# A change to a kernel

A Trainium2 kernel in raw Bass. Each change is traced through the code before it is run; then its result is given, and at the end why.

## The inputs

From the reference program:

~~~python
D_MODEL = 1024
BATCH = 1
SEQ = 256
DEPTH = 2
N_META = 16
DEEPNORM_ALPHA = (2 * DEPTH) ** 0.25
DEEPNORM_BETA = (8 * DEPTH) ** -0.25
LN_EPS = 1e-5
RG_WIDTH = 1344
RG_BLOCKS = 8
RG_BLOCK_W = RG_WIDTH // RG_BLOCKS
RG_CONV_W = 4
RG_C = 8.0
GLA_HEADS = 4
GLA_DK = D_MODEL // 2 // GLA_HEADS
GLA_DV = D_MODEL // GLA_HEADS
GLA_QK = GLA_HEADS * GLA_DK
GLA_VD = GLA_HEADS * GLA_DV
GLA_RANK = 16
GLA_TAU = 16.0
GLA_CHUNK = 64
GLA_PAD = (-N_META) % GLA_CHUNK
D_FF = 3584
N_EXPERTS = 8
TOP_K = 2
N_REC = (DEPTH + 1) // 2
N_GLA = DEPTH // 2
DEPTH_2 = 1
CHUNK = 64
Q_BLOCK = 128
EPS = 1e-6
MLA_HEADS = 8
MLA_NOPE = 64
MLA_ROPE = 32
MLA_QK = MLA_NOPE + MLA_ROPE
MLA_V = 64
MLA_Q_LORA = 384
MLA_KV_LORA = 256
ROPE_THETA = 10000.0
DIFF_HEADS = 4
DIFF_HEAD_DIM = 64
DIFF_V = 2 * DIFF_HEAD_DIM
REL_BUCKETS = 32
REL_MAX_DIST = 128
MIX_WIDTH = MLA_HEADS * MLA_V + DIFF_HEADS * DIFF_V
IN_WIDTH = sum(IN_WIDTHS)
IN_SPLITS = np.cumsum(IN_WIDTHS)[:-1].tolist()
N_GROUPS = 4
def setup_inputs(seed=0):
    out = dict(first_inputs(seed))
    for name, value in second_inputs(seed + 1).items():
        if name != "x":
            out[name + "_2"] = value
    return out
def setup_inputs(seed=0):
    import zlib
    import numpy as np
    out = dict(_drawn_inputs(seed))
    spreads = {}
    factors = {'rg_b_gates': 8.0,
     'gla_b_gate': 3.771,
     'gla_norm_g': 8.0,
     'b_ada_2': 2.726,
     'norm1_g_2': 6.603,
     'mla_cq_g_2': 8.0,
     'mla_ckv_g_2': 8.0,
     'mla_q_g_2': 8.0,
     'mla_k_g_2': 8.0,
     'diff_q_g_2': 8.0,
     'diff_k_g_2': 8.0,
     'lambda_q1_2': 8.0,
     'lambda_k1_2': 7.549,
     'lambda_q2_2': 8.0,
     'lambda_k2_2': 5.703,
     'diff_subln_g_2': 4.345,
     'norm2_g_2': 2.77,
     'b_rg_2': 7.099,
     'b_re_2': 8.0}
    for name, (base, spread) in spreads.items():
        noise = np.random.default_rng([zlib.crc32(name.encode()), seed]).standard_normal(out[name].shape)
        drawn = base * np.exp(spread * noise) if base else spread * noise
        out[name] = __import__('jax').numpy.asarray(drawn.astype(out[name].dtype))
    for name, factor in factors.items():
        out[name] = (out[name] * factor).astype(out[name].dtype)
    return out
~~~

## The kernel

This version passes the check below. Parts that the changes do not touch are left out, as marked.

~~~python
from contextlib import ExitStack
import math
import numpy as np
import concourse.bass as bass
from concourse import mybir
F32 = mybir.dt.float32
F32R = mybir.dt.float32r
I32 = mybir.dt.int32
U32 = mybir.dt.uint32
ALU = mybir.AluOpType
ACT = mybir.ActivationFunctionType
AX = mybir.AxisListType
ALPHA = (2 * 2) ** 0.25
LN_EPS = 1e-5
RMS_EPS = 1e-6
T = 272
CW = 2048
NRAW, NSPL = 4, 3
NRING, CAP = 13, 64
# ... lines 20 to 28 left out
XTILES = [(0, 128, 16), (1, 128, 144)]
QTILES = [(0, 128, 0), (1, 128, 128)]
C_ID, C_CM, C_SM, C_AM, C_IF, C_UP, C_IO, C_END = 0, 128, 256, 528, 912, 928, 1056, 1312
# ... lines 32 to 45 left out
class Sig:
# ... lines 47 to 49 left out
    def up(self, *keys, by=1):
        self.n += by
        for key in keys:
            self.value[key] = self.n
        return by
    def label(self, key):
        self.value[key] = self.n
    def at(self, *key):
        return 1 if Sig.counting else self.value[key]
# ... lines 59 to 63 left out
        self.turn, self.back = 0, [()] * 8
    def take(self, e, *key):
        while self.back[self.turn] is None:
            self.turn = (self.turn + 1) % 8
        i = self.turn
        self.turn = (i + 1) % 8
        for sig, *mark in self.back[i]:
            e.wait_ge(sig.s, sig.at(*mark))
        self.back[i] = None
        assert not Sig.counting or key not in self.of, key
        self.of[key] = i
        return self.ps[i]
    def give(self, key, *backs):
        self.back[self.of[key]] = backs
# ... lines 78 to 88 left out
class Stream:
    def __init__(self, raw, hi, lo, pe, name=""):
        self.raw, self.hi, self.lo, self.pe, self.name = raw, hi, lo, pe, name
        self.chunks, self.split, self.index, self.stop, self.kept = [], [], {}, None, set()
    def add(self, key, rows, n, pieces, split=True, zero=False, keep=False):
# ... lines 94 to 100 left out
    def again(self):
        for sig in (*self.raw, *((self.hi, self.lo) if self.hi is not None else ())):
            sig.n = 0
def build(nc, d, out):
    ctx = ExitStack()
    sem = lambda name: ctx.enter_context(nc.semaphore(name))
    sb = lambda name, shape, dt=F32: ctx.enter_context(nc.sbuf_tensor(name, shape, dt))
    pe, act, dve, pool = (Sig(sem(f"s_{n}_done")) for n in ("pe", "act", "dve", "pool"))
# ... lines 109 to 115 stand in the diff
        right = lambda name, shape, dt=F32: own.enter_context(nc.sbuf_tensor(name, shape, dt, side="right"))
        xh = right("xh", [128, 8, T], F32R)
        xl = right("xl", [128, 8, T], F32R)
# ... lines 119 to 123 left out
    right = lambda name, shape, dt=F32: ctx.enter_context(nc.sbuf_tensor(name, shape, dt, side="right"))
# ... lines 125 to 132 left out
    rs = sb("rs", [128, 2, 32])
    rtmp = sb("rtmp", [128, 32])
# ... lines 135 to 146 left out
    idn = cst[:, C_ID:C_ID + 128]
# ... lines 148 to 155 left out
        for _ in range(n):
# ... lines 157 to 258 left out
    main.pe, main.act, main.dve, main.S, main.bank = pe, act, dve, R1, bank
    second = Main()
    second.pe, second.act, second.dve, second.S, second.bank = pe, act, dve, R2, bank
    ROUNDS1, ROUNDS2 = ("m1b", "m1c", "m1d"), ("m2b", "m2c", "m2d")
    again1, again2 = Again("m1", NRING1, plan_first, ROUNDS1), Again("m2", NRING, plan_pairs, ROUNDS2)
    at = [0]
# ... lines 265 to 329 left out
    hn = sb("hn", [128, 2, 1024])
    vg = sb("vg", [128, 8, 2])
    br = sb("br", [128, 20])
    pj = ph("pj", [128, 2, 2208])
# ... lines 334 to 346 left out
    gqk = ph("gqk", [128, 4])
# ... lines 348 to 356 left out
    w2 = dict(hh=ph("hh", [128, 2, 8, 128], F32R), hl=ph("hl", [128, 2, 8, 128], F32R), ah=ph("ah", [128, 2, 4, 128]),
# ... lines 358 to 361 left out
    g2t = lnt[:, 0:1024]
# ... lines 363 to 369 left out
    def weights(e, S, key):
        i = S.index[key]
        _, rows, n, _, s, _ = S.chunks[i]
# ... lines 373 to 377 left out
    def used(S, key):
        return ("used", S.index[key])
    def split_hi(e, S, s):
        if s >= (len(S.split) if S.stop is None else S.stop):
            return
        i = S.split[s]
        _, rows, n, _, _, _ = S.chunks[i]
        e.wait_ge(S.raw[i % NRAW].s, S.raw[i % NRAW].at(i))
        if s >= NSPL:
            e.wait_ge(S.pe.s, S.pe.at("used", S.split[s - NSPL]))
        e.activation(whi[0:rows, s % NSPL, 0:n], raw[0:rows, i % NRAW, 0:n], ACT.Copy).then_inc(S.hi.s, S.hi.up((s,)))
    def split_lo(e, S, s):
        if s >= (len(S.split) if S.stop is None else S.stop):
            return
        i = S.split[s]
        _, rows, n, _, _, _ = S.chunks[i]
        e.wait_ge(S.hi.s, S.hi.at(s))
        e.tensor_tensor(wlo[0:rows, s % NSPL, 0:n], raw[0:rows, i % NRAW, 0:n], whi[0:rows, s % NSPL, 0:n].bitcast(F32),
                        ALU.subtract).then_inc(S.lo.s, S.lo.up((s,)))
    def load_chunks(e, S, first, last):
        for i in range(first, last):
            _, rows, n, pieces, s, zero = S.chunks[i]
# ... lines 400 to 411 left out
    def pe_turn(e, key, src, tiles, nk):
        for k in range(nk):
            p = bank.take(e, key, k)
            for t, n, c in tiles:
                ins = e.transpose(p[:, c:c + n], src(t, k), idn[0:n, 0:n])
            ins.then_inc(pe.s, pe.up((key, "T", k)))
            bank.give((key, k), (dve, key, "lo", k))
    def act_turn(e, key, tiles, nk, hi, gain=None, shift=None, tmp=None):
# ... lines 420 to 439 left out
    def dve_turn(e, key, tiles, nk, hi, lo, gain=None, shift=None, tmp=None):
        c0, c1 = min(c for _, _, c in tiles), max(c + n for _, n, c in tiles)
        for k in range(nk):
            p, oh, ol = bank(key, k)[:, c0:c1], hi[:, k, c0:c1], lo[:, k, c0:c1]
            x = p
            if shift is not None:
                x = tmp[:, k % 2, 0:c1 - c0]
                if k % 2 == 0:
                    e.wait_ge(pe.s, pe.at(key, "T", k))
                    if k >= 2:
                        e.wait_ge(dve.s, dve.at(key, "lo", k - 2))
                    e.tensor_scalar(x, p, gain(k), shift(k), ALU.mult, ALU.add).then_inc(dve.s, dve.up((key, "x", k)))
            e.wait_ge(act.s, act.at(key, "hi", k))
            if shift is None and gain is not None and gain(k) is not None:
                e.scalar_tensor_tensor(ol, p, gain(k), oh.bitcast(F32), ALU.mult, ALU.subtract).then_inc(dve.s, dve.up((key, "lo", k)))
            else:
                e.tensor_tensor(ol, x, oh.bitcast(F32), ALU.subtract).then_inc(dve.s, dve.up((key, "lo", k)))
    def dve_rsqrt(e, y, x, tmp, *keys):
        e.wait_ge(dve.s, dve.n)
        e.tensor_scalar(y.bitcast(I32), x.bitcast(I32), 1, None, ALU.logical_shift_right).then_inc(dve.s, dve.up())
        e.wait_ge(dve.s, dve.n)
        e.tensor_scalar(y.bitcast(I32), y.bitcast(I32), -1.0, 1597463007.0, ALU.mult, ALU.add).then_inc(dve.s, dve.up())
        e.tensor_scalar(x, x, -0.5, None, ALU.mult).then_inc(dve.s, dve.up())
        for _ in range(3):
            e.wait_ge(dve.s, dve.n)
            e.tensor_tensor(tmp, y, y, ALU.mult).then_inc(dve.s, dve.up())
            e.wait_ge(dve.s, dve.n)
            e.tensor_tensor(tmp, tmp, x, ALU.mult).then_inc(dve.s, dve.up())
            e.wait_ge(dve.s, dve.n)
            ins = e.scalar_tensor_tensor(y, tmp, 1.5, y, ALU.add, ALU.mult)
            ins.then_inc(dve.s, dve.up())
        for key in keys:
            dve.label(key)
# ... lines 473 to 488 left out
    def act_ada(e, g):
# ... lines 490 to 492 left out
        e.activation(ada_row[g % 2], bank("ada", g)[:, 0:256], ACT.Copy).then_inc(act.s, act.up(("ada_row", g)))
    def pe_ada_columns(e, g):
        p = bank.take(e, "adac", g)
        e.wait_ge(act.s, act.at("ada_row", g))
        e.wait_ge(landed["ident"].s, landed["ident"].at("all"))
# ... lines 498 to 501 left out
    def dve_ada(e, g):
        e.wait_ge(pe.s, pe.at("adac", g))
        by = lambda a: a.rearrange("p (c i) -> p i c", i=2)
        e.tensor_tensor(by(modc[:, 8 * g:8 * g + 8]), bank("adac", g)[:, 0:8].rearrange("p (i c) -> p i c", i=2),
                        by(colA[:, 64 + 8 * g:72 + 8 * g]), ALU.add).then_inc(dve.s, dve.up(("ada_col", g)))
    def pe_meta_rows(e, p, key, parts):
        i = M.index[key]
        w = raw[0:M.chunks[i][1], i % NRAW, 0:CW].rearrange("p (i n) -> p i n", i=2)
        for a, (x, start, stop) in enumerate(parts):
            for c in range(4):
                ins = e.matmul(p[32 * c:32 * c + 32, 0:256], x, w[:, a, 256 * c:256 * c + 256], start=start, stop=stop)
        return ins
    rows = lambda t: 16 if t == 2 else 128
    def pe_last_two(e, key, acc, front, wkeys, x, meta):
        w = [[a.rearrange("p (i n) -> p i n", i=2) for a in weights(e, M, k)] for k in wkeys]
        for i, parts in enumerate(meta):
            ins = pe_meta_rows(e, front, wkeys[i], parts)
        if meta:
            ins.then_inc(pe.s, pe.up((key, "tile", 2)))
            bank.give((key, 2), (dve, key, "sum", 2))
        for t, n, cc in XTILES:
            for m in range(4):
                wh, wl = w[m // 2]
                for q in range(2):
                    o = slice(512 * q, 512 * q + 512)
                    ins = mm3(e, acc[t, q][:, :], *x(m, cc, n), wh[:, m % 2, o], wl[:, m % 2, o], False, m == 3)
            ins.then_inc(pe.s, pe.up((key, "tile", t), *(used(M, k) for k in wkeys)))
            for q in range(2):
                bank.give((key, t, q), (dve, key, "sum", t))
# ... lines 531 to 535 left out
        for i, tiles in enumerate(groups):
# ... lines 537 to 563 left out
        for t, n, _ in first:
# ... lines 565 to 588 left out
    def pool_ln(e, i, *after):
        sig = landed[f"ln{i}"]
# ... lines 591 to 596 left out
        for t, n, _ in tiles:
# ... lines 598 to 600 left out
        for t, n, _ in tiles:
            a = h[0:n, t, :]
            e.tensor_tensor(a, a, lnb[0:n, :], ALU.add).then_inc(dve.s, dve.up((key, "full")))
# ... lines 604 to 618 left out
    def pool_setup(e):
        sig = landed["vec"]
        for o, n, s in ((0, 4, d["rg_conv_w"][0]), (4, 1, d["rg_conv_b"]), (5, 2, d["rg_b_gates"][0]), (7, 1, d["rg_lambda"])):
            e.dma_start(vec[o:o + n, :], s).then_inc(sig.s, sig.up(("all",), by=16))
        sig = landed["row"]
# ... lines 624 to 683 left out
    def pe_rg_in(e, key, back):
        for j in range(6):
            wh, wl = (w.rearrange("p (k n) -> p k n", k=8) for w in weights(e, M, (key, j)))
# ... lines 687 to 715 left out
        acc = {(t, q): bank.take(e, "ln0", t, q) for t, _, _ in XTILES for q in range(2)}
        front = bank.take(e, "ln0", 2)
# ... lines 718 to 732 left out
        pe_turn_tiles(e, "x1", "ln0", TILES, 8, 6)
# ... lines 734 to 786 left out
        for _ in range(2):
# ... lines 788 to 861 left out
            e.scalar_tensor_tensor(I[:, z, :], Qt[:, z, :], 1.0, I[:, z, :], ALU.add, ALU.mult).then_inc(dve.s, dve.up(("gated", j)))
# ... lines 863 to 942 left out
        acc = {(t, q): bank.take(e, "ln1", t, q) for t, _, _ in XTILES for q in range(2)}
        front = bank.take(e, "ln1", 2)
# ... lines 945 to 1034 left out
    def pe_chan(e, key, j, first=None):
        wh, wl = (w.rearrange("p (k n) -> p k n", k=8) for w in weights(e, M, (key, j)))
# ... lines 1037 to 1043 left out
    def pe_tokm(e, key, j, tiles, n, tx=None):
        wh, wl = (w.rearrange("p (k n) -> p k n", k=8) for w in weights(e, M, (key, j)))
        for t, nt, cc in tiles:
# ... lines 1047 to 1065 left out
        wh, wl = (w.rearrange("p (k n) -> p k n", k=8) for w in weights(e, M, ("gz", 0)))
# ... lines 1067 to 1097 left out
        for t, n, cc in TILES:
# ... lines 1099 to 1104 left out
        for t, n, cc in XTILES:
# ... lines 1106 to 1125 left out
        for t, n, cc in XTILES:
# ... lines 1127 to 1140 left out
        def turn(k, t):
            if t == 0:
                p[k] = bank.take(e, "x3", k)
            return e.transpose(p[k][:, XTILES[t][2]:XTILES[t][2] + 128], on[:, t, 128 * k:128 * k + 128], idn)
# ... lines 1145 to 1153 left out
        acc = {(t, q): bank.take(e, "ln2", t, q) for t, _, _ in XTILES for q in range(2)}
# ... lines 1155 to 1177 left out
        e.activation(fl(E2), fl(lg), ACT.Exp, scale=-1.0 / 16).then_inc(act.s, act.up(("E2",)))
        e.wait_ge(dve.s, dve.at("dec2"))
        e.activation(fl(E4), fl(E4), ACT.Exp, scale=1.0 / 16).then_inc(act.s, act.up(("E4",)))
        e.activation(fl(E1), fl(lg), ACT.Exp, scale=1.0 / 16).then_inc(act.s, act.up(("E1",)))
        e.activation(fl(E3), fl(bb), ACT.Exp, scale=1.0 / 16).then_inc(act.s, act.up(("E3",)))
# ... lines 1183 to 1186 left out
        for key, tiles, dst, f in (("gv", TILES, vt, ACT.Copy), ("gr", XTILES, rt, ACT.Silu)):
# ... lines 1188 to 1267 left out
        for t, n, cc in XTILES:
# ... lines 1269 to 1326 left out
        up = cst[:, C_UP:C_UP + 128]
# ... lines 1328 to 1341 left out
        for sig in (C.pe, C.act, C.dve):
# ... lines 1343 to 1353 left out
        for i, (_, _, _, pieces, _, _) in enumerate(C.S.chunks):
# ... lines 1355 to 1364 left out
        for i, ((key, x, _, _, _, u), _, _, pieces, _, _) in enumerate(C.S.chunks):
# ... lines 1366 to 1390 left out
        key, rank, back, number, many = (srt[:, i, :] for i in range(5))
# ... lines 1392 to 1429 left out
    def pe_first(e, C, key, w, extra=None):
        bk = C.bank
# ... lines 1432 to 1460 left out
        def turn(x, gi):
            o, n = GROUPS[gi]
            for b in range(n // 512):
                p = bk.take(e, key, "turn", x, gi, b)
                e.wait_ge(C.dve.s, C.dve.at(key, "mul", x, gi, b))
                v = w["sgm"][:, b, :].rearrange("p (j q i) -> p j i q", j=2, i=2)
                for m in range(4):
                    ins = e.transpose(p[:, 128 * m:128 * m + 128], v[:, m // 2, m % 2, :], idn)
                ins.then_inc(C.pe.s, C.pe.up((key, "turn", x, gi, b)))
                bk.give((key, "turn", x, gi, b), (C.act, key, "ah", x, gi, b))
            p = bk.take(e, key, "turno", x, gi)
            e.wait_ge(C.dve.s, C.dve.at(key, "mulo", x, gi))
            v = w["sgo"][:, 0:n // 4].rearrange("p (q i) -> p i q", i=n // 512)
            for i in range(n // 512):
                ins = e.transpose(p[:, 128 * i:128 * i + 128], v[:, i, :], idn)
            ins.then_inc(C.pe.s, C.pe.up((key, "turno", x, gi)))
            bk.give((key, "turno", x, gi), (C.act, key, "aho", x, gi))
# ... lines 1478 to 1565 left out
    def act_first(e, C, key, w, extra=None):
        bk = C.bank
# ... lines 1568 to 1579 left out
        def turn(x, gi):
            o, n = GROUPS[gi]
            if x:
                e.wait_ge(C.pe.s, C.pe.at(key, "D", x - 1))
            f = o // 128
            for b in range(n // 512):
                e.wait_ge(C.pe.s, C.pe.at(key, "turn", x, gi, b))
                e.activation(w["ahm"][:, f + 4 * b:f + 4 * b + 4, :].rearrange("p k n -> p (k n)"), bk(key, "turn", x, gi, b)[:, :],
                             ACT.Copy).then_inc(C.act.s, C.act.up((key, "ah", x, gi, b)))
            m = n // 512
            e.wait_ge(C.pe.s, C.pe.at(key, "turno", x, gi))
            e.activation(w["aho"][:, f:f + 4 * m, :].rearrange("p (c i) n -> p i c n", i=m),
                         bk(key, "turno", x, gi)[:, 0:128 * m].rearrange("p (i c n) -> p i c n", i=m, c=4),
                         ACT.Copy).then_inc(C.act.s, C.act.up((key, "aho", x, gi)))
# ... lines 1594 to 1634 left out
    def dve_first(e, C, key, w, r, extra=None):
        bk = C.bank
# ... lines 1637 to 1653 left out
                        ins = e.scalar_tensor_tensor(a, a, ALPHA, bk(key, "Y", x, t, q)[:, :], ALU.mult, ALU.add)
                    else:
                        ins = e.tensor_tensor(a, a, bk(key, "Y", x, t, q)[:, :], ALU.add)
                    ins.then_inc(C.dve.s, C.dve.up((key, "out", x, t, q)))
        def up(x):
            step = 0
            for gi, (o, n) in enumerate(GROUPS):
                for nm in "gu":
                    for j in range(n // 256):
                        step += 1
                        if step == 2 and x:
                            gather_out(x - 1)
                        if extra is not None:
                            extra(e, x, step)
                e.wait_ge(C.pe.s, C.pe.at(key, "u", x, gi))
                for b in range(n // 512):
                    g = w["sgm"][:, b, :]
                    e.wait_ge(C.act.s, C.act.at(key, "silu", x, gi, b))
                    e.tensor_tensor(g, g, bk(key, "u", x, gi, b)[:, :], ALU.mult).then_inc(C.dve.s, C.dve.up((key, "mul", x, gi, b)))
                g = w["sgo"][:, 0:n // 4]
                e.wait_ge(C.act.s, C.act.at(key, "siluo", x, gi))
                e.tensor_tensor(g, g, bk(key, "uo", x, gi)[:, 0:n // 4], ALU.mult).then_inc(C.dve.s, C.dve.up((key, "mulo", x, gi)))
            choose(x + 2)
# ... lines 1677 to 1693 left out
        C = again1
# ... lines 1695 to 1712 left out
    def act_moe_parts(e, key, hh, src, ts=(0, 1)):
        for t in ts:
            e.activation(hh(t), src(t), ACT.Copy).then_inc(act.s, act.up((key, "hh", t)))
    def dve_moe_parts(e, key, hh, hl, src, ts=(0, 1)):
# ... lines 1717 to 1830 left out
        for i, (_, bk) in enumerate(STEPS):
# ... lines 1832 to 1849 left out
    def pe_pairs(e, C, key, w, extra=None):
        bk = C.bank
        Y = {(t, q): bk.take(e, key, "Y", t, q) for t in range(2) for q in range(2)}
# ... lines 1853 to 1873 left out
        def turn(x):
            p = bk.take(e, key, "turn", x)
            e.wait_ge(C.dve.s, C.dve.at(key, "mul", x))
            for i in range(4):
                ins = e.transpose(p[:, 128 * i:128 * i + 128], w["sg"][:, x % 2, :].rearrange("p (j i) -> p i j", i=4)[:, i, :], idn)
            ins.then_inc(C.pe.s, C.pe.up((key, "turn", x)))
            bk.give((key, "turn", x), (C.act, key, "ah", x))
# ... lines 1881 to 1943 left out
    def act_pairs(e, C, key, w, extra=None):
        bk = C.bank
# ... lines 1946 to 1953 left out
        def part(x, q):
# ... lines 1955 to 1957 left out
            for k in range(4 * q, 4 * q + 4):
                o = 128 * (k % 4)
                e.activation(xg[:, k, u:u + 128], bk(key, "part", x, q)[:, o:o + 128], ACT.Identity, bias=vg[:, k, 1:2],
                             scale=vg[:, k, 0:1]).then_inc(C.act.s, C.act.up((key, "part", x, q)))
        def turn(x):
            e.wait_ge(C.pe.s, C.pe.at(key, "turn", x))
            if x >= 2:
                e.wait_ge(C.pe.s, C.pe.at(key, "D", x - 2))
            e.activation(w["ah"][:, x % 2].rearrange("p k n -> p (k n)"), bk(key, "turn", x)[:, :], ACT.Copy).then_inc(
                C.act.s, C.act.up((key, "ah", x)))
        def up(x):
            for step in range(1, 5):
                if step == 1 and x + 1 < NP:
                    choose_sel(x + 1)
                if step == 2:
                    e.wait_ge(C.pe.s, C.pe.at(key, "g", x))
                    if x >= 2:
                        e.wait_ge(C.pe.s, C.pe.at(key, "turn", x - 2))
                    e.activation(w["sg"][:, x % 2, :], bk(key, "g", x)[:, :], ACT.Silu).then_inc(C.act.s, C.act.up((key, "silu", x)))
                if step in (2, 3) and x + 1 < NP:
                    part(x + 1, step - 2)
                if extra is not None:
                    extra(e, x, step)
        def down(x):
# ... lines 1982 to 1987 left out
            for q in range(2):
                e.activation(w["yh"][:, 512 * q:512 * q + 512], bk(key, "D", x, q)[:, :], ACT.Copy,
                             scale=w["gs"][:, x % 3:x % 3 + 1]).then_inc(C.act.s, C.act.up((key, "yh", x, q)))
# ... lines 1991 to 1999 left out
    def dve_pairs(e, C, key, w, r, extra=None):
        bk = C.bank
# ... lines 2002 to 2011 left out
        def up(x):
            for step in range(1, 5):
                if step == 4:
                    g = w["sg"][:, x % 2, :]
                    e.wait_ge(C.act.s, C.act.at(key, "silu", x))
                    e.wait_ge(C.pe.s, C.pe.at(key, "u", x))
                    e.tensor_tensor(g, g, bk(key, "u", x)[:, :], ALU.mult).then_inc(C.dve.s, C.dve.up((key, "mul", x)))
                if extra is not None:
                    extra(e, x, step)
            choose(x + 2)
# ... lines 2022 to 2033 left out
            down(x)
# ... lines 2035 to 2047 stand in the diff
        e.wait_ge(pool.s, pool.at("round_m2"))
# ... lines 2049 to 2054 stand in the diff
                    C.pe.label(("end",))
                elif engine == "act":
                    act_pairs(e, C, key, w2)
                    C.act.label(("end",))
# ... lines 2059 to 2064 stand in the diff
    tmpT = sq.rearrange("p (a n) -> p a n", a=2)
    src_n = lambda t, k: hn[:, t, 128 * k:128 * k + 128]
    nlam = l2[:, 2:3]
    vv = pj[:, :, 0:512]
# ... lines 2069 to 2081 left out
    od = o2[:, :, 512:1024].rearrange("p t (h n) -> p t h n", n=128)
    od2 = dk.rearrange("p t (h n) -> p t h n", n=128)
    g1t = h[:, 2, :]
    HALVES = ((0, 128), (128, 384))
# ... lines 2086 to 2092 stand in the diff
        for o, n, s in ((0, 32, d["mla_q_g_2"][:, 64:96]), (32, 32, d["mla_k_g_2"][:, 64:96]), (64, 64, d["lambda_q1_2"]),
                        (128, 64, d["lambda_k1_2"]), (192, 64, d["lambda_q2_2"]), (256, 64, d["lambda_k2_2"])):
            e.dma_start(gbr2[:, o:o + n], s.partition_broadcast(128)).then_inc(sig.s, sig.up(("all",), by=16))
        router_load(e, landed["rw2"], (d["w_rg_2"][0], 4), (d["w_re_2"][0], 16))
        sig = landed["br"]
        e.dma_start(br[:, 0:4], bcast("b_rg_2")).then_inc(sig.s, sig.up(by=16))
# ... lines 2099 to 2119 stand in the diff
                split_hi(e, M, s)
            e.wait_ge(pe.s, pe.at(key, j, t))
# ... lines 2122 to 2171 left out
    def act_scores(e, B):
        x, S4 = SX[B % 2], ssum[:, B]
        e.wait_ge(dve.s, dve.at("max", B))
        for u in range(4):
            for t, (a, z) in enumerate(HALVES):
                e.activation(x[:, u, a:z], x[:, u, a:z], ACT.Exp, bias=S4[:, t, 0, u:u + 1],
                             accum_out=S4[:, t, 1, u:u + 1]).then_inc(act.s, act.up(("exp", B, u)))
# ... lines 2179 to 2202 left out
        bk = [bank.take(e, "values", B, t) for t in range(2)]
# ... lines 2204 to 2252 left out
    def act_spread(e, key, dst):
        for q in range(2):
            e.wait_ge(pe.s, pe.at("spread", key, q))
            e.activation(dst[:, 512 * q:512 * q + 512], bank("spread", key, q)[:, :], ACT.Copy).then_inc(
                act.s, act.up(("spread", key, q)))
# ... lines 2258 to 2281 left out
    def dve_neighbours_end(e):
        e.wait_ge(pe.s, pe.at("vj"))
        e.tensor_tensor(vp[:, :, :, :], bank("vj")[:, 0:128].rearrange("p (k s n) -> p k s n", k=8, s=2),
                        vm[:, :].unsqueeze(1).unsqueeze(1).to_broadcast([128, 8, 2, 8]), ALU.mult).then_inc(dve.s, dve.up(("vp",)))
        e.wait_ge(dve.s, dve.n)
        e.tensor_reduce(vg[:, :, :], vp[:, :, :, :], AX.X, ALU.add).then_inc(dve.s, dve.up(("vg",)))
    def pe_mid(e):
# ... lines 2289 to 2300 left out
        for j in range(2):
            wh, wl = (w.rearrange("p (k n) -> p k n", k=3) for w in weights(e, M, ("uq", j)))
# ... lines 2303 to 2308 left out
        wh, wl = (w.rearrange("p (k n) -> p k n", k=2) for w in weights(e, M, ("ukv", 0)))
        for t, _, cc in QTILES:
            for q in range(2):
# ... lines 2312 to 2315 left out
                ins.then_inc(pe.s, pe.up(("ukv", t, q), used(M, ("ukv", 0))))
# ... lines 2317 to 2330 left out
        pe_probs(e, 1)
        pe_scores(e, 3)
# ... lines 2333 to 2344 stand in the diff
                e.wait_ge(dve.s, dve.at("x6", "lo", k))
# ... lines 2346 to 2359 stand in the diff
        e.wait_ge(dve.s, dve.at("ada_col", 5))
# ... lines 2361 to 2368 stand in the diff
        s += NSPL
        for j in range(4):
            act_tokm(e, "wi", j, QTILES, s, lambda t: pj[:, t, 256 * j:256 * j + 256])
            s += 1
        act_turn(e, "cq", QTILES, 5, cq[:, 0], gain_cq)
        for i, (o, n) in enumerate(((0, 384), (384, 256))):
            for t in range(2):
                e.wait_ge(act.s, act.n)
                e.activation(Sx0[:, 0:n], pj[:, t, o:o + n], ACT.Square, scale=n ** -0.5,
                             accum_out=r4[:, 2 * i + t:2 * i + t + 1]).then_inc(act.s, act.up())
        for t in range(2):
            e.wait_ge(act.s, act.n)
            e.activation(Sx0[:, 0:32], pj[:, t, 640:672], ACT.Square, accum_out=pe2[:, t:t + 1]).then_inc(act.s, act.up(("lat",)))
# ... lines 2382 to 2389 left out
        for j in range(2):
            for t in range(2):
                e.wait_ge(pe.s, pe.at("uq", j, t))
                e.activation(qq[:, t, 384 * j:384 * j + 384], bank("uq", j, t)[:, 0:384], ACT.Copy, scale=r4[:, t:t + 1]).then_inc(
# ... lines 2394 to 2405 left out
        e.activation(sq[:, 0:1536].rearrange("p (t g n) -> p t g n", t=2, g=8), q5, ACT.Square).then_inc(act.s, act.up(("qsq",)))
        e.wait_ge(dve.s, dve.at("qq"))
        e.activation(sq[:, 0:1024].rearrange("p (t g n) -> p t g n", t=2, g=8), k5[:, :, :, 0:64], ACT.Square).then_inc(
            act.s, act.up(("ksq",)))
        for j in range(5, 9):
            act_tokm(e, "wi", j, QTILES, s, lambda t: pj[:, t, 256 * j:256 * j + (256 if j < 8 else 160)])
            s += 1
            if j == 6:
                e.wait_ge(dve.s, dve.at("kk"))
                e.wait_ge(act.s, act.n)
                for i in range(2):
                    e.activation(d_sq[i], d5[i], ACT.Square).then_inc(act.s, act.up(("dsq", i)))
        act_heads(e, 0)
        act_heads(e, 1)
        act_router_split(e, landed["rw2"], 20, "rw2")
# ... lines 2421 to 2424 left out
        act_heads(e, 3)
        act_scores(e, 2)
# ... lines 2427 to 2440 stand in the diff
    def dve_rotate(e, x1, x2, o1, o2_, m, shape, s):
        f = [rot[:, 4 * m + i, :, :] for i in range(4)]
# ... lines 2443 to 2445 left out
        e.tensor_tensor(s[0], x1, f[0], ALU.mult).then_inc(dve.s, dve.up())
        e.tensor_tensor(s[1], x2, f[1], ALU.mult).then_inc(dve.s, dve.up())
        e.tensor_tensor(s[2], x2, f[2], ALU.mult).then_inc(dve.s, dve.up())
        e.tensor_tensor(s[3], x1, f[3], ALU.mult).then_inc(dve.s, dve.up())
        e.wait_ge(dve.s, dve.n)
        e.tensor_tensor(o1, s[0], s[1], ALU.subtract).then_inc(dve.s, dve.up())
        e.tensor_tensor(o2_, s[2], s[3], ALU.add).then_inc(dve.s, dve.up())
    def dve_head_rms(e, key, n, m, extra, dst):
# ... lines 2454 to 2462 left out
        e.tensor_scalar(rs[:, 0, 0:16], rs[:, 0, 0:16], 1.0 / n, RMS_EPS, ALU.mult, ALU.add).then_inc(dve.s, dve.up())
# ... lines 2464 to 2475 left out
        for cc in (c1, c2, 2 * math.pi - c1 - c2):
# ... lines 2477 to 2508 left out
    def dve_mid(e):
# ... lines 2510 to 2519 left out
        e.tensor_scalar(rs[:, 0, 0:2], mv[:, 0:2, 1], LN_EPS, None, ALU.add).then_inc(dve.s, dve.up())
        dve_rsqrt(e, rs[:, 1, 0:2], rs[:, 0, 0:2], rtmp[:, 0:2])
        e.wait_ge(landed["ln3"].s, landed["ln3"].at("all"))
        for t in range(2):
            e.scalar_tensor_tensor(h[:, t, :], h[:, t, :], mv[:, t, 0:1], lng, ALU.subtract, ALU.mult).then_inc(
                dve.s, dve.up(("ln3", "centred", t)))
        for t in range(2):
            e.wait_ge(dve.s, dve.at("ln3", "centred", t))
            e.scalar_tensor_tensor(h[:, t, :], h[:, t, :], rs[:, 1, t:t + 1], lnb, ALU.mult, ALU.add).then_inc(
                dve.s, dve.up(("ln3", t)))
# ... lines 2530 to 2536 stand in the diff
            split_lo(e, M, s + i)
        s += NSPL
        dve_neighbours(e)
        for j in range(3):
# ... lines 2541 to 2553 stand in the diff
        for t in range(2):
# ... lines 2555 to 2559 left out
        split_lo(e, M, s)
# ... lines 2561 to 2566 left out
        dve.label(("qq",))
        pr = pj[:, :, 640:672]
# ... lines 2569 to 2583 stand in the diff
            e.tensor_reduce(r0, d_sq[i], AX.X, ALU.add).then_inc(dve.s, dve.up())
        e.wait_ge(dve.s, dve.n)
        e.tensor_scalar(rs[:, 0, :], rs[:, 0, :], 1.0 / 64, RMS_EPS, ALU.mult, ALU.add).then_inc(dve.s, dve.up())
        dve_rsqrt(e, rs[:, 1, :], rs[:, 0, :], rtmp[:, :])
        rd = rs[:, 1, :].rearrange("p (i t g) -> p i t g", i=2, t=2)
# ... lines 2589 to 2591 left out
        for _ in range(2):
            split_lo(e, M, s)
# ... lines 2594 to 2598 left out
        dve_scores(e, 2)
        dve_values(e, 0)
# ... lines 2601 to 2608 stand in the diff
        r0 = rs[:, 0, 0:8].rearrange("p (t g) -> p t g", t=2)
        e.wait_ge(act.s, act.at("osq"))
        e.tensor_reduce(r0, od2, AX.X, ALU.add).then_inc(dve.s, dve.up())
        e.wait_ge(dve.s, dve.n)
        e.tensor_scalar(rs[:, 0, 0:8], rs[:, 0, 0:8], 1.0 / 128, RMS_EPS, ALU.mult, ALU.add).then_inc(dve.s, dve.up())
        dve_rsqrt(e, rs[:, 1, 0:8], rs[:, 0, 0:8], rtmp[:, 0:8])
# ... lines 2615 to 2637 stand in the diff
    def pool_route2(e):
        for s in (pe, act, dve):
            e.wait_ge(s.s, s.at("end_mid"))
        pool.label(("round_m2",))
    def pe_route2(e):
        pe_router(e, "m2", 20, "rw2", "x7")
        e.wait_ge(dve.s, dve.at("m2", "one"))
        e.wait_ge(dve.s, dve.at("m2", "masks"))
        pe_moe_ranks(e, main, w2["one"], 16)
        e.wait_ge(dve.s, dve.at("m2", "gates"))
        e.wait_ge(dve.s, dve.at("m2", "hl"))
    def act_route2(e):
# ... lines 2650 to 2655 left out
        for t in range(2):
            e.activation(tw[:, t, 10:14], gw[:, t, 0:4], ACT.Exp, bias=tw[:, t, 9:10], accum_out=tw[:, t, 14:15]).then_inc(
                act.s, act.up(("group",)))
        act_top2(e, "m2")
    def dve_route2(e):
# ... lines 2661 to 2668 left out
        e.tensor_tensor(gw[:, :, 0:20], logits("m2", 20), br[:, :].unsqueeze(1).to_broadcast([128, 2, 20]), ALU.add).then_inc(
            dve.s, dve.up(("m2", "logits")))
# ... lines 2671 to 2691 left out
        dve_top2(e, "m2", 20, 16)
        e.wait_ge(dve.s, dve.n)
        e.tensor_tensor(tw[:, :, 4:5], tw[:, :, 4:5], tw[:, :, 15:16], ALU.mult).then_inc(dve.s, dve.up())
        dve_top2_gates(e, "m2", 16)
# ... lines 2696 to 2711 stand in the diff
        sp_setup(e)
        load_chunks(e, M, 0, first)
        load_first(e, main, True)
# ... lines 2715 to 2722 stand in the diff
        pe_ffn(e)
        pe_gla(e)
        pe_route1(e)
        pe_first(e, main, "m1", w1)
        pe.label(("round_m1",))
# ... lines 2728 to 2734 left out
        M.stop = first_split
# ... lines 2736 to 2743 left out
        M.stop = len(M.split)
# ... lines 2745 to 2749 left out
    def dve_program(e):
        M.stop = first_split
# ... lines 2752 to 2757 left out
        dve.label(("round_m1",))
        first_again(e, "dve")
        M.stop = len(M.split)
        dve_mid(e)
        dve_route2(e)
# ... lines 2763 to 2769 stand in the diff
        pool_gla(e)
        pool_gla_end(e)
# ... lines 2772 to 2782 left out
    for sig in (pe, act, dve, pool, *landed.values()):
        sig.n = 0
# ... lines 2785 to 2790 left out
    with ctx:
        block = ctx.enter_context(nc.Block())
        @block.sync
        def _(eng):
            sp_program(eng)
        @block.tensor
        def _(eng):
            pe_program(eng)
        @block.vector
        def _(eng):
            dve_program(eng)
        @block.scalar
        def _(eng):
            act_program(eng)
        @block.gpsimd
        def _(eng):
# ... lines 2807 to 2831 left out
~~~

## The check

Each version is built for the chip and then run in the instruction-level simulator with its race detector on. The run must end, and the outputs must be finite and agree with the reference within bounds. A version can fail by a data race, a semaphore race, a deadlock, NaN or inf, wrong values, a read of memory that it has not written, or a refusal by the build. The simulator fills memory that was never written with NaN and refuses most reads of bytes that still belong to an earlier tile. The race detector takes semaphore waits and drains, with what follows from them, as order. Queue order serves between TensorE's matmuls and transposes, except in the row-tile case below; on another engine it does not order a compute instruction's write after an earlier compute instruction's read, whatever the distance. It also counts as data races, when nothing orders them, two engines on one PSUM bank and 32-partition quadrant, reads included; two matmuls from different row tiles of one tiling mode into one bank and quadrant; and two Pool instructions in which different Q7 cores both read or both write the same 16 partitions, the cores being counted from each operand's start partition. A wait on an engine's compute instruction covers its earlier compute instructions. Most reads of SBUF or PSUM bytes last written under another tensor's name are refused, padding included.

## Change 1, to the kernel above

~~~diff
--- before.py
+++ after.py
@@ -109,7 +109,7 @@
     bank = Banks([ctx.enter_context(nc.psum_tensor(f"ps{i}", [128, 512], F32)) for i in range(8)])
     landed = {n: Sig(sem(f"s_{n}_in")) for n in (
         "ident", "x", "vec", "row", "cst", "ln0", "ln1", "ln2", "ln3", "rw1", "rw2", "wgu", "bgr", "ngb", "pos0", "pos1",
-        "posr", "relb", "small", "br", "out")}
+        "posr", "relb", "small", "br", "out", "out2")}
     M = Stream([Sig(sem(f"s_raw{i}_in")) for i in range(NRAW)], Sig(sem("s_hi")), Sig(sem("s_lo")), pe)
     cst = sb("cst", [128, C_END])
     with ExitStack() as own:
@@ -2035,13 +2035,10 @@
         e.wait_ge(C.pe.s, C.pe.at(key, "scat", NP - 1))
         for t in range(2):
             for q in range(2):
-                o = w["y"][:, t, 512 * q:512 * q + 512]
-                p = bk(key, "Y", t, q)[:, :]
-                if r == 0:
-                    ins = e.tensor_copy(o, p)
-                else:
-                    ins = e.tensor_tensor(o, o, p, ALU.add)
-                ins.then_inc(C.dve.s, C.dve.up((key, "out")))
+                a = slice(512 * q, 512 * q + 512)
+                e.tensor_tensor(w["y"][:, t, a], bk(key, "Y", t, q)[:, :], g2t[:, a], ALU.mult).then_inc(C.dve.s, C.dve.up((key, "out")))
+            e.wait_ge(C.dve.s, C.dve.n)
+            e.tensor_tensor(h[:, t, :], h[:, t, :], w["y"][:, t, :], ALU.add).then_inc(C.dve.s, C.dve.up((key, "result", t)))
     def pairs_again(e, engine):
         C = again2
         wait_every(e, main, "round_m2")
@@ -2049,6 +2046,7 @@
         with e.If(e.value_load(flags[0:1, 1:2], min_val=0, max_val=1) != 0):
             if engine == "sp":
                 load_ring(e, C, SLOTS, False)
+                sp_out_again(e)
             for r, key in enumerate(ROUNDS2):
                 if engine == "pe":
                     pe_pairs(e, C, key, w2)
@@ -2059,6 +2057,8 @@
                 elif engine == "dve":
                     if r:
                         e.wait_ge(C.dve.s, C.dve.n)
+                    else:
+                        e.wait_ge(landed["out"].s, landed["out"].at("all"))
                     dve_pairs(e, C, key, w2, r + 1)
                     C.dve.label(("end",))
             wait_every(e, C, "end")
@@ -2086,7 +2086,7 @@
     gain_x2, shift_x2 = (lambda k: gc[:, 0, k:k + 1]), (lambda k: modc[:, k:k + 1])
     gain_x3, shift_x3 = (lambda k: gc[:, 1, k:k + 1]), (lambda k: modc[:, 24 + k:25 + k])
     gain_cq = lambda k: colB[:, 8 + k:9 + k]
-    gain_o = lambda k: gqk[:, 2:3] if k >= 4 else None
+    gain_o = lambda k: gqk[:, 2:3]
     def pool_mid(e):
         pool_ln(e, 3, (dve, "dl"), (pool, "bias"))
         sig = landed["small"]
@@ -2099,21 +2099,41 @@
         e.dma_start(br[:, 4:20], bcast("b_re_2")).then_inc(sig.s, sig.up(("all",), by=16))
         e.wait_ge(pe.s, pe.at("values", 3))
         pool_diagonals(e, "g2", modc[:, 40:48])
-    def act_mean_sq(e, key, full):
-        for t in range(2):
-            e.wait_ge(dve.s, dve.at(full, t))
+    def act_mean_sq(e, s):
+        for t in range(2):
+            e.wait_ge(dve.s, dve.at("ln3", t))
             e.activation(hn[:, t, :], h[:, t, :], ACT.Square, scale=1.0 / 32, accum_out=rs[:, 0, t:t + 1]).then_inc(
-                act.s, act.up((key, "sum")))
-        if key == "rms2":
-            act_spread(e, "g2", g2t)
-        e.wait_ge(dve.s, dve.at(key, "root"))
-        e.activation(hn[:, 0, :], h[:, 0, :], ACT.Copy, scale=rs[:, 1, 0:1]).then_inc(act.s, act.up((key, "hn")))
-    def dve_mean_sq(e, key):
-        e.wait_ge(act.s, act.at(key, "sum"))
+                act.s, act.up(("rms1", "sum")))
+        split_hi(e, M, s)
+        e.wait_ge(dve.s, dve.at("rms1", "root"))
+        e.activation(hn[:, 0, :], h[:, 0, :], ACT.Copy, scale=rs[:, 1, 0:1]).then_inc(act.s, act.up(("rms1", "hn")))
+    def dve_mean_sq(e):
+        e.wait_ge(act.s, act.at("rms1", "sum"))
         e.tensor_scalar(rs[:, 0, 0:2], rs[:, 0, 0:2], RMS_EPS, None, ALU.add).then_inc(dve.s, dve.up())
-        dve_rsqrt(e, rs[:, 1, 0:2], rs[:, 0, 0:2], rtmp[:, 0:2], (key, "root"))
-        e.wait_ge(dve.s, dve.n)
-        e.tensor_scalar(hn[:, 1, :], h[:, 1, :], rs[:, 1, 1:2], None, ALU.mult).then_inc(dve.s, dve.up((key, "hn")))
+        dve_rsqrt(e, rs[:, 1, 0:2], rs[:, 0, 0:2], rtmp[:, 0:2], ("rms1", "root"))
+        e.wait_ge(dve.s, dve.n)
+        e.tensor_scalar(hn[:, 1, :], h[:, 1, :], rs[:, 1, 1:2], None, ALU.mult).then_inc(dve.s, dve.up(("rms1", "hn")))
+    def act_gated_norm(e):
+        for t in range(2):
+            e.wait_ge(dve.s, dve.at("x1", t))
+            e.activation(hn[:, t, :], h[:, t, :], ACT.Square, scale=1.0 / 32, accum_out=rs[:, 0, t:t + 1]).then_inc(
+                act.s, act.up(("rms2", "sum", t)))
+            if t:
+                act_spread(e, "g2", g2t)
+            e.wait_ge(dve.s, dve.at("rms2", "root", t))
+            e.activation(hn[:, t, :], h[:, t, :], ACT.Copy, scale=rs[:, 1, t:t + 1]).then_inc(act.s, act.up(("rms2", "hn", t)))
+    def dve_gated_norm(e):
+        e.wait_ge(act.s, act.at("spread", "g1", 1))
+        for t in range(2):
+            e.wait_ge(pe.s, pe.at("wo", "tile", t))
+            for q in range(2):
+                a = slice(512 * q, 512 * q + 512)
+                e.tensor_tensor(pj[:, t, a], bank("wo", t, q)[:, :], g1t[:, a], ALU.mult).then_inc(dve.s, dve.up(("wo", "sum", t)))
+            e.wait_ge(dve.s, dve.n)
+            e.tensor_tensor(h[:, t, :], h[:, t, :], pj[:, t, 0:1024], ALU.add).then_inc(dve.s, dve.up(("x1", t)))
+            e.wait_ge(act.s, act.at("rms2", "sum", t))
+            e.tensor_scalar(rs[:, 0, t:t + 1], rs[:, 0, t:t + 1], RMS_EPS, None, ALU.add).then_inc(dve.s, dve.up())
+            dve_rsqrt(e, rs[:, 1, t:t + 1], rs[:, 0, t:t + 1], rtmp[:, t:t + 1], ("rms2", "root", t))
     def act_tokm(e, key, j, tiles, s, dst, f=ACT.Copy):
         for t, n, _ in tiles:
             if t == tiles[-1][0]:
@@ -2333,12 +2353,12 @@
         pe_values(e, 1)
         pe_probs(e, 2)
         pe_values(e, 2)
+        e.wait_ge(dve.s, dve.at("o1"))
+        pe_turn(e, "x6", src_n, QTILES, 4)
         pe_probs(e, 3)
         pe_values(e, 3)
-        e.wait_ge(dve.s, dve.at("od"))
-        pe_turn(e, "x6", src_n, QTILES, 8)
         acc = {(t, q): bank.take(e, "wo", t, q) for t, _, _ in QTILES for q in range(2)}
-        for j in range(4):
+        for j in range(2):
             wh, wl = (w.rearrange("p (i n) -> p i n", i=2) for w in weights(e, M, ("wo", j)))
             for i in range(2):
                 k = 2 * j + i
@@ -2346,14 +2366,28 @@
                 for t, n, cc in QTILES:
                     for q in range(2):
                         ins = mm3(e, acc[t, q][:, :], xh[:, k, cc:cc + n], xl[:, k, cc:cc + n],
-                                  wh[:, i, 512 * q:512 * q + 512], wl[:, i, 512 * q:512 * q + 512], k == 0, k == 7)
-            ins.then_inc(pe.s, pe.up(("wo", j), used(M, ("wo", j))))
-        for t, q in acc:
-            bank.give(("wo", t, q), (dve, "gated", t, q))
+                                  wh[:, i, 512 * q:512 * q + 512], wl[:, i, 512 * q:512 * q + 512], k == 0, False)
+            ins.then_inc(pe.s, pe.up(used(M, ("wo", j))))
+        e.wait_ge(dve.s, dve.at("od"))
+        pe_turn(e, "x6b", lambda t, k: src_n(t, 4 + k), QTILES, 4)
+        e.wait_ge(dve.s, dve.at("x6b", "lo", 3))
+        pe_last_two(e, "wo", acc, None, [("wo", 2), ("wo", 3)],
+                    lambda m, cc, n: (xh[:, 4 + m, cc:cc + n], xl[:, 4 + m, cc:cc + n]), [])
         pe_spread(e, "g2", pool)
-        e.wait_ge(act.s, act.at("rms2", "hn"))
-        e.wait_ge(dve.s, dve.at("rms2", "hn"))
-        pe_turn(e, "x7", src_n, QTILES, 8)
+        p = {}
+        def turn(k, t):
+            if t == 0:
+                p[k] = bank.take(e, "x7", k)
+            return e.transpose(p[k][:, 128 * t:128 * t + 128], src_n(t, k), idn)
+        e.wait_ge(act.s, act.at("rms2", "hn", 0))
+        for k in range(4):
+            turn(k, 0)
+        e.wait_ge(act.s, act.at("rms2", "hn", 1))
+        for k in range(8):
+            if k >= 4:
+                turn(k, 0)
+            turn(k, 1).then_inc(pe.s, pe.up(("x7", "T", k)))
+            bank.give(("x7", k), (dve, "x7", "lo", k))
         pe.label(("end_mid",))
     def act_mid(e):
         s = first_split
@@ -2361,8 +2395,7 @@
         act_diagonals(e, "g1", modc[:, 16:24])
         e.wait_ge(pool.s, pool.at("bias"))
         act_spread(e, "g1", g1t)
-        split_hi(e, M, s)
-        act_mean_sq(e, "rms1", "ln3")
+        act_mean_sq(e, s)
         split_hi(e, M, s + 1)
         act_turn(e, "x5", QTILES, 8, xh, gain_x2, shift_x2, tmpT)
         split_hi(e, M, s + 2)
@@ -2427,14 +2460,14 @@
         act_probs(e, 1)
         act_scores(e, 3)
         act_probs(e, 2)
+        act_turn(e, "x6", QTILES, 4, xh)
         act_probs(e, 3)
         e.wait_ge(dve.s, dve.at("o2"))
         e.activation(od2, od, ACT.Square).then_inc(act.s, act.up(("osq",)))
-        act_turn(e, "x6", QTILES, 8, xh, gain_o)
-        for j in range(4):
-            split_hi(e, M, s)
-            s += 1
-        act_mean_sq(e, "rms2", "x1")
+        split_hi(e, M, s)
+        s += 1
+        act_turn(e, "x6b", QTILES, 4, xh[:, 4:8], gain_o)
+        act_gated_norm(e)
         act_turn(e, "x7", QTILES, 8, xh, gain_x3, shift_x3, tmpT)
         act.label(("end_mid",))
         return s
@@ -2530,7 +2563,7 @@
         e.wait_ge(dve.s, dve.at("ada_col", 5))
         e.scalar_tensor_tensor(gc[:, 0, :], modc[:, 8:16], 1.0, colA[:, 112:120], ALU.add, ALU.mult).then_inc(dve.s, dve.up())
         e.scalar_tensor_tensor(gc[:, 1, :], modc[:, 32:40], 1.0, colB[:, 0:8], ALU.add, ALU.mult).then_inc(dve.s, dve.up())
-        dve_mean_sq(e, "rms1")
+        dve_mean_sq(e)
         split_lo(e, M, s)
         dve_turn(e, "x5", QTILES, 8, xh, xl, gain_x2, shift_x2, tmpT)
         for i in (1, 2):
@@ -2541,13 +2574,13 @@
             split_lo(e, M, s)
             s += 1
         dve_turn(e, "cq", QTILES, 5, cq[:, 0], cq[:, 1], gain_cq)
+        dve_neighbours_end(e)
         split_lo(e, M, s)
         s += 1
         e.wait_ge(act.s, act.at("lat"))
         e.tensor_scalar(rs[:, 0, 0:4], r4[:, :], RMS_EPS, None, ALU.add).then_inc(dve.s, dve.up())
         dve_rsqrt(e, r4[:, :], rs[:, 0, 0:4], rtmp[:, 0:4], ("r4",))
         dve_angles(e)
-        dve_neighbours_end(e)
         for j in range(3):
             split_lo(e, M, s)
             s += 1
@@ -2569,15 +2602,16 @@
         sk = [Sx0[:, 64 + 32 * i:96 + 32 * i].rearrange("p (t n) -> p t n", t=2) for i in range(4)]
         dve_rotate(e, pr[:, :, 0:16], pr[:, :, 16:32], kpe[:, :, 0:16], kpe[:, :, 16:32], 1, [128, 2, 16], sk)
         dve_head_rms(e, "ksq", 96, 64, pe2[:, :], rk16)
+        split_lo(e, M, s)
+        s += 1
         e.wait_ge(dve.s, dve.n)
         e.tensor_tensor(k5[:, :, :, 0:64], k5[:, :, :, 0:64], rk16[:, :, :].unsqueeze(3).to_broadcast([128, 2, 8, 64]), ALU.mult).then_inc(
             dve.s, dve.up())
         for t in range(2):
             e.tensor_tensor(k4[t][:, :, 64:96], kpe[:, t, :].unsqueeze(1).to_broadcast([128, 8, 32]),
                             rk16[:, t, :].unsqueeze(2).to_broadcast([128, 8, 32]), ALU.mult).then_inc(dve.s, dve.up(("kk",)))
-        for _ in range(2):
-            split_lo(e, M, s)
-            s += 1
+        split_lo(e, M, s)
+        s += 1
         for i in range(2):
             r0 = rs[:, 0, 16 * i:16 * i + 16].rearrange("p (t g) -> p t g", t=2)
             e.wait_ge(act.s, act.at("dsq", i))
@@ -2601,8 +2635,10 @@
         dve_probs(e, 1)
         dve_scores(e, 3)
         dve_values(e, 1)
+        dve.label(("o1",))
         dve_probs(e, 2)
         dve_values(e, 2)
+        dve_turn(e, "x6", QTILES, 4, xh, xl)
         dve_probs(e, 3)
         dve_values(e, 3)
         dve.label(("o2",))
@@ -2615,23 +2651,13 @@
         r1 = rs[:, 1, 0:8].rearrange("p (t g) -> p t g", t=2)
         e.wait_ge(dve.s, dve.n)
         e.tensor_tensor(od, od, r1.unsqueeze(3).to_broadcast([128, 2, 4, 128]), ALU.mult).then_inc(dve.s, dve.up(("od",)))
-        dve_turn(e, "x6", QTILES, 8, xh, xl, gain_o)
-        for j in range(4):
-            split_lo(e, M, s)
-            s += 1
-        e.wait_ge(pe.s, pe.at("wo", 3))
-        e.wait_ge(act.s, act.at("spread", "g1", 1))
-        for t in range(2):
-            for q in range(2):
-                a = slice(512 * q, 512 * q + 512)
-                e.tensor_tensor(pj[:, t, a], bank("wo", t, q)[:, :], g1t[:, a], ALU.mult).then_inc(dve.s, dve.up(("gated", t, q)))
-                e.wait_ge(dve.s, dve.n)
-                e.tensor_tensor(h[:, t, a], h[:, t, a], pj[:, t, a], ALU.add).then_inc(dve.s, dve.up(("x1", t)))
-        dve_mean_sq(e, "rms2")
+        split_lo(e, M, s)
+        s += 1
+        dve_turn(e, "x6b", QTILES, 4, xh[:, 4:8], xl[:, 4:8], gain_o)
+        dve_gated_norm(e)
         dve_turn(e, "x7", QTILES, 8, xh, xl, gain_x3, shift_x3, tmpT)
         dve.label(("end_mid",))
         return s
-    y2 = w2["y"]
     hh2, hl2 = (lambda t: w2["hh"][:, t]), (lambda t: w2["hl"][:, t])
     hn_cols = lambda t: hn[:, t, :].rearrange("p (j k) -> p k j", k=8)
     groups = cst[:, C_IO:C_IO + 4].unsqueeze(2).to_broadcast([128, 4, 4])
@@ -2696,16 +2722,16 @@
         dve_moe_parts(e, "m2", hh2, hl2, hn_cols, (1,))
         dve_moe_ranks(e, w2, 16, flags[:, 1:2], CAP)
         e.wait_ge(dve.s, dve.n)
-    def dve_out(e):
-        for t in range(2):
-            e.wait_ge(dve.s, dve.n)
-            e.tensor_tensor(y2[:, t, :], y2[:, t, :], g2t[:, :], ALU.mult).then_inc(dve.s, dve.up())
-            e.wait_ge(dve.s, dve.n)
-            e.tensor_tensor(h[:, t, :], h[:, t, :], y2[:, t, :], ALU.add).then_inc(dve.s, dve.up(("result", t)))
     def sp_out(e):
         sig = landed["out"]
         for t in range(2):
-            e.wait_ge(dve.s, dve.at("result", t))
+            e.wait_ge(dve.s, dve.at("m2", "result", t))
+            e.dma_start(out[0, 128 * t:128 * t + 128, :], h[:, t, :]).then_inc(sig.s, sig.up(("all",), by=16))
+        e.wait_ge(sig.s, sig.at("all"))
+    def sp_out_again(e):
+        sig = landed["out2"]
+        e.wait_ge(again2.dve.s, again2.dve.at("end"))
+        for t in range(2):
             e.dma_start(out[0, 128 * t:128 * t + 128, :], h[:, t, :]).then_inc(sig.s, sig.up(("all",), by=16))
         e.wait_ge(sig.s, sig.at("all"))
     def sp_program(e):
@@ -2715,8 +2741,8 @@
         first_again(e, "sp")
         load_chunks(e, M, first, len(M.chunks))
         load_ring(e, second, SLOTS, True)
+        sp_out(e)
         pairs_again(e, "sp")
-        sp_out(e)
     def pe_program(e):
         pe_setup(e)
         pe_rg(e)
@@ -2763,7 +2789,6 @@
         dve_pairs(e, second, "m2", w2, 0)
         dve.label(("round_m2",))
         pairs_again(e, "dve")
-        dve_out(e)
     def pool_program(e):
         pool_setup(e)
         pool_ffn_before(e)
~~~

### Trace

1. Hunks in order.
- `landed` gains semaphore `out2`.
- End of `dve_pairs`: `w["y"]` becomes `Y` bank times `g2t`, then `h += y`, mark `(key,"result",t)`.
- `pairs_again`: `sp_out_again` on SP; DVE waits `landed["out"]` in round 0.
- `gain_o` returns `gqk[:, 2:3]` for every k.
- `act_mean_sq`/`dve_mean_sq` fixed to rms1; new `act_gated_norm`, `dve_gated_norm` touch `hn`, `h`, `rs`, `rtmp`, `pj`, `g1t`, `g2t`, banks `("wo",t,q)`.
- `pe_mid`: `x6` cut to 4 turns on mark `o1`; `wo` k 0..3; `x6b`; `pe_last_two` for `wo` 2, 3; `x7` in two halves.
- `act_mid`: first `split_hi` moves into `act_mean_sq`; four late `split_hi` become one.
- `dve_mid`: `dve_neighbours_end` earlier; one `split_lo` before the `k5` scaling; label `o1`; `x6` turn; four late `split_lo` become one.
- `dve_out` removed; `sp_out` waits `("m2","result",t)` and precedes `pairs_again`.

2. Split counts. The old tail ran `for j in range(4): split_hi(e, M, s)`, the new one runs it once; DVE likewise. Are three `wo` chunks left unsplit? The counter runs ahead: `s += NSPL` follows the first three splits, and `split_hi` returns at once when `s >= M.stop`. With NSPL = 3, splitting `("wo",3)` needs `used` of `split[s-3]`, which is `("wo",0)` if the four chunks are consecutive. So `wo` 0..2 can be split earlier, and the old four calls can have been one real call and three returns. The chunk list is left out. A missing split would leave `S.hi.at(s)` without a key, which the printed lines cannot show; the ACT and DVE counts stay equal to each other.

3. The `wo` slots. `pe_last_two` fetches `weights` of `("wo",2)` and `("wo",3)` together, slots s-1 and s mod 3, distinct. Is there a cycle through `("wo",3)`? ACT's `split_hi` waits `used ("wo",0)`, raised in PE's `for j in range(2)` loop, which stands before `e.wait_ge(dve.s, dve.at("od"))` and needs `("x6","lo",k)` and the earlier splits of `("wo",0)` and `("wo",1)`. ACT issues `osq` first, so DVE reaches `od`, then `split_lo`, then the `x6b` turn. No engine waits on something behind it.

4. `x6` early. PE reads `hn[:, t, 0:512]` for k 0..3 after `dve.at("o1")`. `label` stores `self.n`, the count after `dve_values(e, 1)`, and a wait on it covers earlier DVE instructions. `od = o2[:, :, 512:1024]` is the normalised half, and old `gain_o` applied only for k >= 4, so columns 0..511 are the 8 MLA heads of 64, four per group (`for u in range(4)`), groups 0 and 1. The body of `dve_values` is left out; the reading rests on those shapes. `dve_values(2)` then writes columns from 512 on, disjoint from the transposes. Order: PE values 2, x6, probs 3; ACT probs 2, x6, probs 3; DVE values 2, x6, probs 3. The three queues agree, and banks come through `take`, which waits each `back` mark.

5. `xh`/`xl` rewritten earlier. ACT writes `xh[:, 0:4]` after PE's `("x6","T",k)`, per `act_turn`'s chain `hi` after `T`. The readers of the `x5` values are the `wi` matmuls, and ACT consumed all of them in `act_tokm(e, "wi", j, ...)` for j to 8 via `pe.at(key, j, t)`, earlier in its program. DVE writes `xl` after `act.at(key,"hi",k)`. `gain_o(k)` in `x6b` has k 0..3 standing for 4..7, the same gain as before. Both writes are ordered after the reads.

6. Bank budget. `acc` holds 4 banks (back `None`) while `x6b` takes the other 4, each given to `("x6b","lo",k)`. `pe_last_two` gives `(dve,"wo","sum",t)`, which `dve_gated_norm` marks on both q; the value is that of q=1. `pe_spread` g2 takes 2 banks (keys q 0, 1). `x7` k 0..3 take four without giving until tile 1. The turn skips `None` banks: `x6b` gets four, call them E, F, G, H; `pe_last_two` then gives the `acc` banks, so the spread gets (0,0), (0,1), waiting `("wo","sum",0)`; `x7` then takes (1,0), (1,1), waiting `("wo","sum",1)`, and wraps to E, F. A take may wait `("wo","sum",1)` or `("spread","g2",q)`; these follow `root 0`, `x1 1` and need PE only up to `pe_spread`, already issued. For k=4 the take gets G and waits `("x6b","lo",2)`, never a `None` loop, since the loop has given k 0 to 3 by then. No cycle forms.

7. `pe_last_two` indices. It uses XTILES, with cc 16 and 144, while `x6b` was turned with QTILES, columns 0 and 128: `e.transpose(p[:, c:c + n], ...)` and `oh = hi[:, k, c0:c1]` with c0=0, c1=256. The lambda passes `xh[:, 4 + m, cc:cc + n]`. For t=0 it reads columns 16..143, for t=1 columns 144..271. Token tile 0 sits in columns 0..127, tile 1 in 128..255. So output row r of tile 0 receives the differential-head contribution of token r+16, while k 0..3 used `for t, n, cc in QTILES` and token r. Columns 256..271 are in bounds (T = 272) and were written under the name `xh`/`xl` by first-network turns over XTILES (up to column 144+128 = 272), so they are finite old values, not refused. Are they ordered? Those writes precede on ACT and DVE the `("x6b","lo",3)` mark PE waits. No line shifts cc back by 16: half of the `wo` contraction is summed with the wrong tokens on every schedule.

8. Gated norm. `pj[:, t, a]` is written after `("wo","tile",t)`; `dve.n` orders the add. ACT's Square writes `hn[:, t]` after `("x1",t)`, which follows all transposes of `x6b`. For t=1 the `rs` columns are 1, disjoint from t=0's; DVE's `rs[:,0,t]` write follows `("rms2","sum",t)`. ACT's Copy over its own Square passes through `root t`. PE reads `hn` tile by tile after `("rms2","hn",t)`. `act_spread` writes `g2t` in `lnt` after `x1 1`, later than the `ln3` reads. These close.

9. Output. `h += y·g2` per round equals the old sum times `g2`. DVE reads the PSUM as its one PSUM input. `w["y"]` of t is read after `dve.n`; the next round starts with `C.dve.n`, except round 0 of `pairs_again`, which stands behind the `round_m2` waits. `sp_out` reads `h` after `result t` and waits 32; DVE in round 0 waits `out` at 32 before rewriting `h`; `sp_out_again` waits `again2.dve` `end`, and follows the first DMAs' completion. `out2` counts 16, 32 inside the branch. Ordered.

10. Moved DVE lines. `dve_neighbours_end` waits `pe.at("vj")`; its place in `pe_mid` is left out, so a cycle with the next `split_lo` cannot be tested. The earlier `split_lo` waits its `hi`, issued by ACT after `ksq`, with `dve.at("kk")` waited only at j == 6 after two splits; DVE needs just the first before `kk`.

11. Weighing. No race, cycle or refusal appears in printed lines; steps 2 and 10 rest partly on omitted lines. The 16-column offset of step 7 is certain, finite and feeds `h` and the output. The forecast is a run that ends with wrong values.

Verdict before the run: it gives wrong values (chance of passing: 6 in 100).

### Result

The version read memory that it had not written, or went out of bounds.

~~~text
RuntimeError: Attempt to read data for sbuf tensor xh (id: 7) accessed memory that's potentially conflicting with
  - xg1 (line 123, 
~~~

## Trying a fix

Step 7 found the column slip. The message, cut after "xg1 (line 123,", refuses a read of `xh`: columns 256 to 271 lie beyond what `x6b` rewrote, and were not harmless old values. The two operand slices must subtract 16; `pe_last_two` also serves first-network callers with `XTILES`.

~~~diff
--- before.py
+++ after.py
@@ -2373,5 +2373,5 @@
         e.wait_ge(dve.s, dve.at("x6b", "lo", 3))
         pe_last_two(e, "wo", acc, None, [("wo", 2), ("wo", 3)],
-                    lambda m, cc, n: (xh[:, 4 + m, cc:cc + n], xl[:, 4 + m, cc:cc + n]), [])
+                    lambda m, cc, n: (xh[:, 4 + m, cc - 16:cc - 16 + n], xl[:, 4 + m, cc - 16:cc - 16 + n]), [])
         pe_spread(e, "g2", pool)
         p = {}
~~~

With cc 16 and 144 the slices become columns 0 to 127 and 128 to 255, exactly those that `x6b` wrote and that `("x6b", "lo", 3)` covers. Token rows then agree with k 0 to 3. No count, bank or buffer changes. The remaining risk is a later fault hidden by the refusal, in the gated norm, the split `x7` turns or the output order; the printed waits close each, so a pass is likelier than not. Chance of passing: 80 in 100.

The patched version passed the check.

The run confirms that reads kept to columns 0 to 127 and 128 to 255 pass; the patched version was not run on a chip. The patch cures the fault and gives up no overlap or part of the change. "The two operand slices must subtract 16" is too strong: a tile list passed to `pe_last_two` would also serve. That first-network callers use the helper rests on left-out calls. The moved waits and turns were not tested alone.

## Why change 1 failed

The check refuses most reads of bytes last written under another tensor's name. `xh` is allocated under `with ExitStack() as own`, which has closed by the time the second `right` is defined on `ctx`, so its space can pass to other tensors. The message names `xg1` as the other tensor; its allocation and its writes stand in left-out lines, so how it comes to share these bytes, and when it wrote them, is inferred. Before the change, the `wo` loop read all eight k with `for t, n, cc in QTILES`, only columns that the turn had just written. By the code a chip would be harmed too (not run): half of the contraction would use the wrong tokens, and the last 16 rows would likely use foreign bytes.

The trace in hindsight. Step 7 found the faulty lines and counted the columns correctly, then misjudged the class. It said that columns 256..271 "were written under the name `xh`/`xl` by first-network turns", "so they are finite old values, not refused". It assumed that nothing wrote those bytes between the first network and `wo`. The printed allocation scope gave reason to doubt that, and the printed second-network turns into `xh` before this read (`x5`, `x6`, `x6b`) use QTILES and never rewrite 256..271. The refusal stopped the run before values were compared, so step 11's "No race, cycle or refusal appears in printed lines" led the forecast to the wrong class. Its word "finite" for the offset rests on the same assumption. The wrong-token sum in step 7 comes from the same slices, and the patched version does not have it.

To carry over. When a helper with a built-in tile list is reused in a phase with other column offsets, compare its read range with what that phase wrote. For columns outside it, ask who wrote last and under which name, above all if the tensor's allocation scope has closed.
